# A change to a kernel

A Trainium2 kernel in Tile. Each change is traced through the code before it is run; then its result is given, and at the end why.

## The inputs

From the reference program:

~~~python
D_MODEL = 2048
BATCH = 1
SEQ = 256
DEPTH = 2
CTX_LEN = 256
GRID_W = 64
N_MIXERS = 3
RMS_EPS = 1e-6
F32 = jnp.float32
DN_DK = 128
DN_DV = 128
DN_HK = D_MODEL // 128
DN_HV = 2 * DN_HK
DN_QK = DN_HK * DN_DK
DN_VW = DN_HV * DN_DV
DN_CONV_CH = 2 * DN_QK + DN_VW
DN_CONV_K = 5
DN_CHUNK = 64
DN_PROJ = DN_CONV_CH + DN_VW + 4 * DN_HV
DA_DK = 128
DA_H = D_MODEL // (2 * DA_DK)
DA_QK = 2 * DA_H * DA_DK
DA_VW = DA_H * 2 * DA_DK
DA_PROJ = 2 * DA_QK + 2 * DA_VW
DA_BLOCK = 128
ROPE_THETA = 10000.0
NA_DH = 128
NA_H = D_MODEL // NA_DH
NA_W = NA_H * NA_DH
NA_PROJ = 4 * NA_W
NA_WR = 8
NA_WC = 16
kernel_name = 'hybrid_dit_deltanet_diffattn_natten'
_drawn_inputs = setup_inputs
def setup_inputs(seed: int = 0) -> dict:
    key = jax.random.key(seed)
    ks = iter(jax.random.split(key, 32))
    nrm = lambda shape, scale: jax.random.normal(next(ks), shape, F32) * scale
    n_dn = len(range(0, DEPTH, N_MIXERS))
    n_da = len(range(1, DEPTH, N_MIXERS))
    n_na = len(range(2, DEPTH, N_MIXERS))
    x = nrm((BATCH, SEQ, D_MODEL), 1.0)
    c = nrm((BATCH, D_MODEL), 1.0)
    ctx = nrm((BATCH, CTX_LEN, D_MODEL), 1.0)
    c_ctx = nrm((D_MODEL,), 1.0)
    norm_w = 1.0 + nrm((DEPTH, D_MODEL), 0.02)
    ada_w = nrm((DEPTH, D_MODEL, 3 * D_MODEL), D_MODEL ** -0.5)
    ada_b = nrm((DEPTH, 3 * D_MODEL), 0.02)
    dn_w_in = nrm((n_dn, D_MODEL, DN_PROJ), D_MODEL ** -0.5)
    dn_conv_w = nrm((n_dn, DN_CONV_CH, DN_CONV_K), DN_CONV_K ** -0.5)
    dn_a_log = jnp.log(jax.random.uniform(next(ks), (n_dn, 2, DN_HV), F32, 1.0, 16.0))
    dt = jnp.exp(jax.random.uniform(next(ks), (n_dn, 2, DN_HV), F32, math.log(1e-3), math.log(1e-1)))
    dn_dt_bias = dt + jnp.log(-jnp.expm1(-dt))
    dn_onorm_w = 1.0 + nrm((n_dn, DN_DV), 0.02)
    dn_w_out = nrm((n_dn, DN_VW, D_MODEL), DN_VW ** -0.5)
    da_w_in = nrm((n_da, D_MODEL, DA_PROJ), D_MODEL ** -0.5)
    da_lambda = nrm((n_da, 4, DA_DK), 0.1)
    da_subln_w = 1.0 + nrm((n_da, 2 * DA_DK), 0.02)
    da_w_out = nrm((n_da, DA_VW, D_MODEL), DA_VW ** -0.5)
    na_w_in = nrm((n_na, D_MODEL, NA_PROJ), D_MODEL ** -0.5)
    na_rpb = nrm((n_na, NA_H, 2 * NA_WR - 1, 2 * NA_WC - 1), 0.1)
    na_w_out = nrm((n_na, NA_W, D_MODEL), NA_W ** -0.5)
    final_norm_w = 1.0 + nrm((D_MODEL,), 0.02)
    return {'x': x, 'c': c, 'ctx': ctx, 'c_ctx': c_ctx,
            'norm_w': norm_w, 'ada_w': ada_w, 'ada_b': ada_b,
            'dn_w_in': dn_w_in, 'dn_conv_w': dn_conv_w, 'dn_a_log': dn_a_log, 'dn_dt_bias': dn_dt_bias,
            'dn_onorm_w': dn_onorm_w, 'dn_w_out': dn_w_out,
            'da_w_in': da_w_in, 'da_lambda': da_lambda, 'da_subln_w': da_subln_w, 'da_w_out': da_w_out,
            'na_w_in': na_w_in, 'na_rpb': na_rpb, 'na_w_out': na_w_out,
            'final_norm_w': final_norm_w}
def setup_inputs(seed=0):
    import zlib
    import numpy as np
    out = dict(_drawn_inputs(seed))
    spreads = {}
    factors = {'norm_w': 3.875,
     'dn_onorm_w': 5.545,
     'da_lambda': 7.695,
     'da_subln_w': 8.0,
     'final_norm_w': 2.876}
    for name, (base, spread) in spreads.items():
        noise = np.random.default_rng([zlib.crc32(name.encode()), seed]).standard_normal(out[name].shape)
        drawn = base * np.exp(spread * noise) if base else spread * noise
        out[name] = __import__('jax').numpy.asarray(drawn.astype(out[name].dtype))
    for name, factor in factors.items():
        out[name] = (out[name] * factor).astype(out[name].dtype)
    return out
~~~

## The kernel

This version passes the check below. Parts that the changes do not touch are left out, as marked.

~~~python
import math
from contextlib import ExitStack
import numpy as np
import concourse.bass as bass
import concourse.tile as tile
from concourse import mybir
from concourse._compat import with_exitstack
F32 = mybir.dt.float32
F32R = mybir.dt.float32r
F16 = mybir.dt.float16
BF16 = mybir.dt.bfloat16
AF = mybir.ActivationFunctionType
ALU = mybir.AluOpType
AX = mybir.AxisListType
PSUM = bass.MemoryType.PSUM
DRAM = bass.MemoryType.DRAM
P = 128
# ... lines 18 to 25 stand in the diff
C_ID, C_ONE, C_TRI, C_GA, C_MAIN = 0, 128, 256, 512, 1024
C_LV, C_COS, C_SIN, C_E16, C_END = 1024, 1920, 2176, 2432, 2688
def make_consts():
    c = np.zeros((P, C_END), np.float32)
    j = np.arange(P)[:, None]
    i = np.arange(P)[None, :]
# ... lines 32 to 35 left out
    ga = np.stack([j < i, j > i, j <= i, j >= i], 1)
    c[:, C_GA:C_GA + 4 * P] = np.where(ga, 0.0, -1e30).reshape(P, 4 * P)
# ... lines 38 to 41 left out
    c[:, C_E16:] = np.eye(16, dtype=np.float32).reshape(1, 256)
    t = np.arange(256)
    half = 64
    inv = (np.float32(10000.0) ** (-np.arange(0, half, 2, dtype=np.float32) / np.float32(half))).astype(np.float32)
    ar = (t // 64).astype(np.float32)[:, None] * inv
    ac = (t % 64).astype(np.float32)[:, None] * inv
    ang = np.concatenate([ar, ar, ac, ac], -1).astype(np.float64)
    c[:, C_COS:C_COS + 256] = np.cos(ang).T
    c[:, C_SIN:C_SIN + 256] = np.sin(ang).T * np.where(np.arange(P) % 64 < 32, 1.0, -1.0)[:, None]
    return c
@with_exitstack
def body(ctx, tc, D, d, out):
    nc = tc.nc
    KT = D // P
    G = KT
    HV = 2 * KT
    NB = 4 * HV
    DAH = KT // 2
    NU = 2 * HV
    def pool(name, bufs=1, space=None, side=None, **kw):
# ... lines 62 to 66 left out
    cst = ctx.enter_context(pool("cst"))
    dram = ctx.enter_context(pool("dram", space=DRAM))
    wp = ctx.enter_context(pool("wp", side="right"))
    def mm(o, l, r, start=True, stop=True):
        nc.tensor.matmul(o, l, r, start=start, stop=stop)
    cs = cst.tile([P, C_MAIN], F32, name="cs")
    nc.sync.dma_start(cs, d["consts"][:, :C_MAIN])
    ident = cs[:, C_ID:C_ID + P]
    ones = cs[:, C_ONE:C_ONE + P]
    gam = cs[:, C_GA:C_GA + 4 * P].rearrange("p (s d i) -> p s d i", s=2, d=2)
    mhalf = cst.tile([P, 8], F32, name="mhalf")
    nc.vector.memset(mhalf, -0.5)
    def rsqrt_small(o, i, n, mul, eps, tag="rs_t"):
        tmp = cst.tile([P, 8], F32, name=tag, tag=tag, bufs=2)
        nc.vector.tensor_scalar(tmp[:, :n], i, mul, eps, ALU.mult, ALU.add)
        nc.gpsimd.tensor_tensor(o, tmp[:, :n], mhalf[:, :n], ALU.pow)
    def load_small(name, shape, src, pl=None):
        t = (pl or cst).tile(shape, F32, name=name)
        nc.sync.dma_start(t, src)
        return t
# ... lines 87 to 96 stand in the diff
    nc.vector.tensor_tensor(abw, ab1, nw, ALU.mult)
    shv = [cst.tile([P, KT, 2], F32, name=f"shv{l}") for l in range(2)]
# ... lines 99 to 105 stand in the diff
    def ada_put(l, ct, ps, act=False):
        kind, k = divmod(ct, KT)
        o = (shv, scv, gtv)[kind][l][:, k, :]
        if act:
            sc, bi = (nw[:, l, k:k + 1], abw[:, l, k:k + 1]) if kind == 1 else (1.0, ab[:, l, ct:ct + 1])
            nc.scalar.activation(o, ps, AF.Identity, scale=sc, bias=bi)
        elif kind == 1:
# ... lines 113 to 173 stand in the diff
        e.tensor_tensor(lo, src, hi.bitcast(F32), ALU.subtract)
    dve_lo = [False]
    step_ = [256]
    def w_pieces(src, nm):
# ... lines 178 to 180 left out
        for q in range(n // sub):
            r = raw_tile(src[:, q * sub:(q + 1) * sub], f"{nm}r{q}")
            for e in range(0, sub, ss):
                hi, lo = (wp.tile([P, ss], F32R, tag=f"w{x}", name=f"{nm}{x}{q}{e}", bufs=3) for x in ("hi", "lo"))
                split(hi, lo, r[:, e:e + ss], "dve" if dve_lo[0] and q % 2 == 0 else "pool")
                yield q * sub + e, ss, hi, lo
    def rstd_rows(acc, ntok, ptile, dg):
        nt = ntok // P
        ps = ptile()
        for i in range(nt):
            mm(ps[:, i:i + 1], acc[:, i * P:(i + 1) * P], ones[:, 0:1])
        rt = cst.tile([P, 4], F32, name="rr_t", bufs=2)
        rsqrt_small(rt[:, :nt], ps[:, :nt], nt, 1.0 / D, EPS)
        nc.vector.tensor_tensor(dg[:, :nt], ident.unsqueeze(1).to_broadcast([P, nt, P]),
                                rt[:, :nt].unsqueeze(2).to_broadcast([P, nt, P]), ALU.mult)
# ... lines 196 to 198 left out
    def make_h(x, kt, rrow, l, hhi, hlo, tmp, eng):
        t = tmp.tile([P, T], F32, tag="mh", name=f"mh{l}_{kt}", bufs=2)
        for s, xs in enumerate(x):
            sl = slice(s * 256, (s + 1) * 256)
            eng.tensor_tensor(t[:, sl], xs, rrow[:, sl], ALU.mult)
            nc.scalar.activation(t[:, sl], t[:, sl], AF.Identity,
                                 bias=shv[l][:, kt, s:s + 1], scale=scv[l][:, kt, s:s + 1])
        nc.scalar.copy(hhi[:, kt, :], t)
# ... lines 207 to 213 stand in the diff
    hp = pool("hp", reuse_waits="tile")
    hpool = hp.__enter__()
    hhi = hpool.tile([P, KT, T], F32R, name="hhi")
    hlo = {}
    def hl(kt):
        if kt not in hlo:
            hlo[kt] = hpool.tile([P, T], F32R, tag="hlo", name=f"hlo{kt}", bufs=KT)
        return hlo[kt]
    psm_cm = pool("psm", space=PSUM, reuse_waits="tile")
    psm = psm_cm.__enter__()
    def pt_(tag, bufs):
        return psm.tile([P, T], F32, tag=tag, name=tag, bufs=bufs)
    pj = lambda: pt_("pj", 2)
    tr = lambda: pt_("tr", 1)
    iv = lambda: pt_("iv", 2)
    gq = lambda: pt_("gq", 1)
    def sb():
        return psm.tile([P, 2, 2, P], F32, tag="sb", name="sb", bufs=1)
    def so():
# ... lines 233 to 258 stand in the diff
        for kt in range(1, KT):
            sq = t0.tile([P, T], F32, tag="mh", name=f"sq{kt}", bufs=2)
            nc.scalar.activation(sq, xt[kt], AF.Square)
            nc.vector.tensor_tensor(acc0, acc0, sq, ALU.add)
        rrow0 = t0.tile([P, T], F32, name="rrow0")
        nc.scalar.copy(rrow0, rstd_rows(acc0, T, lambda: so().rearrange("p a b i -> p (a b i)"),
                                         t0.tile([P, 4, P], F32, name="rr_dg0")))
    SK = 2
    EARLY = [("ba", d["wba"], so()), ("k0", d["win"][0, 1], pj()), ("q0", d["win"][0, 0], pj()),
             ("v00", d["win"][0, 2], iv()), ("v01", d["win"][0, 3], iv())]
    if G > 1:
        EARLY.append(("k1", d["win"][1, 1], sb()))
    if NB < P:
        EARLY = EARLY[1:]
    early = {n: (ps if len(ps.shape) == 2 else ps.rearrange("p a b i -> p (a b i)")) for n, _, ps in EARLY}
    np_ = 0
# ... lines 275 to 288 stand in the diff
            w = SK * P
            r = t0.tile([P, w], F32, tag="er", name=f"e{n}r{k0}", bufs=4)
            nc.sync.dma_start(r, src[:, k0 * P:k0 * P + w])
            hi = t0.tile([P, w], F32R, tag="eh", name=f"e{n}h{k0}", bufs=8)
            lo = t0.tile([P, w], F32R, tag="el", name=f"e{n}l{k0}", bufs=8)
            split(hi, lo, r)
            for k in range(SK):
                kt, ks = k0 + k, slice(k * P, (k + 1) * P)
                ps = early[n]
# ... lines 298 to 305 stand in the diff
    e16 = cst.tile([P, 16, 16], F32, name="e16")
    nc.sync.dma_start(e16, d["consts"][:, C_E16:].rearrange("p (j i) -> p j i", j=16))
    fw = load_small("fw", [P, KT], d["fw"])
    onw = load_small("onw", [P, 1], d["onw"])
    sw = load_small("sw", [P, 2], d["sw"])
    lam = load_small("lam", [P, 4], d["lam"])
    onw_h = cst.tile([P, 1], F32, name="onw_h")
    nc.vector.tensor_scalar(onw_h, onw, 0.5, None, ALU.mult)
    sw_h = cst.tile([P, 2], F32, name="sw_h")
    nc.vector.tensor_scalar(sw_h, sw, 0.5 * (1.0 - LAM_INIT), None, ALU.mult)
    def project(src, nm, rhs_hi, rhs_lo, n=T, ps=None, done=None):
        if done in early:
            return early[done]
        if ps is None:
            ps = pj()
        for off, step, hi, lo in w_pieces(src, nm):
# ... lines 322 to 328 left out
    dl_cm = pool("dl", side="right", reuse_waits="tile")
    dl = dl_cm.__enter__()
    zt = dl.tile([P, 1024], F16, name="zt", tag="m16", bufs=4)
    nc.vector.memset(zt, 0.0)
    full = lambda a: a.rearrange("u (j i) -> j u i", i=P)[:P]
    diag = lambda a: bass.AP(tensor=a[:].tensor, offset=a[:].offset, ap=[[16 * P + 16, 64], [P, 16], [1, 16]])
    for i in range(2):
# ... lines 336 to 342 stand in the diff
    eg = dl.tile([P, NCH, 2, HV], F32, name="eg")
    kd = dl.tile([P, NCH, 2, HV], F32, name="kd")
    egl = dl.tile([P, NCH, 2, HV], F32, name="egl")
    def gates():
        class t1:
            @staticmethod
            def tile(shape, dt, name, tag, bufs=2):
                return dl.tile(shape, dt, name="gt_" + name, tag=tag, bufs=dict(at=3, x=1, cy=1, jk=1, y=1, grm=1, gra=1).get(tag, bufs))
        if NB < P:
# ... lines 352 to 354 left out
            nc.vector.tensor_copy(z[:, :, :NB], rb[:, :KT * NB].rearrange("p (k c) -> p k c", c=NB))
# ... lines 356 to 368 left out
        pt = gq()
        for c in range(NCH):
            nc.tensor.transpose(pt[:, c * P:(c + 1) * P], baT[:, c * P:(c + 1) * P], ident)
        ba = t1.tile([P, NCH, 2, 2, HV], F32, name="ba", tag="at")
        nc.vector.tensor_copy(ba.rearrange("p c d k h -> p c (d k h)"),
                              pt.rearrange("p (c x) -> p c x", c=NCH)[:, :, :NB])
        sh = [P, NCH, 2, HV]
        n = NCH * 2 * HV
# ... lines 377 to 381 left out
        wide = lambda a: a.unsqueeze(1).to_broadcast(sh)
        nc.vector.tensor_tensor(t, ba[:, :, :, 1, :], wide(adt[:, 1]), ALU.add)
        nc.scalar.activation(e, t, AF.Abs)
        nc.scalar.activation(e, e, AF.Exp, scale=-1.0)
        nc.vector.tensor_scalar(u, e, 2.0, None, ALU.add)
# ... lines 387 to 390 left out
        for k in (15, 13, 11, 9, 7, 5, 3):
            nc.vector.scalar_tensor_tensor(fl(w), fl(w), 2.0 / k, fl(e), ALU.add, ALU.mult)
        nc.vector.scalar_tensor_tensor(fl(w), fl(w), 2.0, fl(u), ALU.add, ALU.mult)
        nc.vector.scalar_tensor_tensor(fl(w), fl(t), 0.0, fl(w), ALU.max, ALU.add)
        ea = t1.tile([P, 2, HV], F32, name="ea", tag="jk", bufs=1)
        nc.scalar.activation(ea, adt[:, 0], AF.Exp)
# ... lines 397 to 405 left out
        for c in range(NCH):
            p3 = (gq, sp)[c % 2]()
            for dd in range(2):
                mm(p3[:HV, dd * P:(dd + 1) * P], g[:, c, dd, :], cs[:, C_TRI + dd * P:C_TRI + (dd + 1) * P])
            r = t1.tile([HV, 2, P], F32, name="gr", tag="y", bufs=1)
            nc.scalar.copy(r.rearrange("p d i -> p (d i)"), p3[:HV, :2 * P])
            nc.sync.dma_start(gc_d[c].rearrange("(d h) i -> h d i", d=2), r)
        nc.vector.tensor_copy(t, ba[:, :, :, 0, :])
        nc.scalar.activation(e, t, AF.Exp, scale=-1.0)
        nc.vector.tensor_scalar(e, e, 1.0, None, ALU.add)
# ... lines 416 to 424 left out
    def conv_silu(ps, ci, nm):
        y = dl.tile([P, 2, 256], F32, tag="cy", name=f"cy{nm}", bufs=1)
        pv = ps.rearrange("p (s t) -> p s t", s=2)
        w = lambda k: convw[:, ci, k:k + 1]
        nc.scalar.activation(y, pv, AF.Copy, scale=w(2))
        for k in (0, 1, 3, 4):
# ... lines 431 to 433 left out
            nc.vector.scalar_tensor_tensor(y[:, :, ys], pv[:, :, xs], w(k), y[:, :, ys], ALU.mult, ALU.add)
        yf = y.rearrange("p s t -> p (s t)")
        th = dl.tile([P, T], F32, tag="th", name=f"th{nm}", bufs=2)
        nc.scalar.activation(th, yf, AF.Tanh, scale=0.5)
        return yf, th
    def silu2(o, th, y):
        nc.vector.scalar_tensor_tensor(o, th, 1.0, y, ALU.add, ALU.mult)
# ... lines 441 to 443 left out
    class Res:
        def __init__(self, n):
            self.free = n
# ... lines 447 to 449 left out
    res = {k: Res(n) for k, n in dict(pj=2, th=2, kT=3, qT=3, v=3, sz0=2,
                                      sz1=2, gq=1, m=4, uf=8, at=3).items()}
    class Drive:
# ... lines 453 to 455 left out
        def add(self, prio, gen, lat=0.0):
            self.live.append([prio, self.now + lat, gen, None])
        def set(self, *k, lat=0.0):
            ev(*k).at = self.now + lat
        def ok(self, x):
# ... lines 461 to 463 left out
            if isinstance(w, tuple):
                return res[w[0]].free >= w[1]
            return x[1] <= self.now
        def step(self, x):
            if isinstance(x[3], tuple):
                res[x[3][0]].free -= x[3][1]
# ... lines 470 to 473 left out
            elif isinstance(r, Event) or isinstance(r[0], str):
# ... lines 475 to 489 left out
    dr = Drive()
    LX = 1.8
    def free(k, n=1, lat=0.0):
        if lat:
            dr.add(0, later(k, n), lat)
        else:
            res[k].free += n
# ... lines 497 to 500 left out
    def post_k(g, ps):
        nm = f"g{g}k"
        yield ("th", 1)
        y, th = conv_silu(ps, KT + g, nm)
# ... lines 505 to 516 left out
        jk = dl.tile([P, P], F32, tag="jk", name=f"jk{g}", bufs=1)
# ... lines 518 to 531 left out
    def post_q(g, ps):
        nm = f"g{g}q"
# ... lines 534 to 536 left out
        rq = dl.tile([P, 4], F32, tag="rq", name=f"rq{g}", bufs=3)
        y, th = conv_silu(ps, g, nm)
# ... lines 539 to 558 left out
        th = dl.tile([P, T], F32, tag="th", name=f"zth{g}{h}", bufs=2)
        nc.scalar.activation(th, ps, AF.Tanh, scale=0.5)
# ... lines 561 to 573 left out
        y, th = conv_silu(ps, 2 * KT + 2 * g + h, f"g{g}v{h}")
# ... lines 575 to 588 left out
    def filler():
# ... lines 590 to 592 left out
        for kind, g in seq:
# ... lines 594 to 596 left out
            nm = f"g{g}{kind}"
# ... lines 598 to 634 left out
    def block_inv(g, half, m16):
        par = half
        nm = f"{g}{half}"
# ... lines 638 to 640 left out
        X = dl.tile([64, 16, 16], F32, tag="bX", name=f"bX{nm}", bufs=1)
        Y = dl.tile([64, 16, 16], F32, tag="bY", name=f"bY{nm}", bufs=1)
        pr = dl.tile([64, 16, 16], F32, tag="bP", name=f"bP{nm}", bufs=1)
# ... lines 644 to 658 left out
    def stream_m():
        for g in range(G):
            yield ev("kT", g)
            kT = sts[g]["kT"]
            for half in range(2):
# ... lines 664 to 668 left out
                nm = f"{g}{half}"
# ... lines 670 to 689 left out
    def stream_lev(p):
        yield ev("conv", 0, "v0")
        yield ev("conv", 0, "v1")
        for g in range(G):
            for half in range(2):
# ... lines 695 to 709 left out
                for n in range(4, 7):
# ... lines 711 to 717 left out
                    pu = iv()
                    for u in range(4):
                        mm(pu[:, u * P:(u + 1) * P], R[:, u], U[:, u])
                    if last:
                        uf = dl.tile([P, 4, P], F16, tag="uf", name=f"uf{g}{c}", bufs=8)
                        nc.scalar.copy(uf, quad(pu))
                        st.setdefault("uf", {})[c] = uf
                        yield 0.22, 1.5 * LX
                        dr.set("uf", g, c)
                    else:
                        U2 = t16("U")
                        pt = iv()
# ... lines 730 to 732 left out
                        nc.scalar.copy(Tm, quad(pt))
                        nc.scalar.copy(U, quad(pu))
                        yield 0.43, 30 / 10
    def stream_at():
        for g in range(G):
# ... lines 738 to 741 left out
            for half in range(2):
                yield ("at", 2)
                yield ("gq", 1)
                pg = gq()
# ... lines 746 to 751 left out
                    at = dl.tile([P, 4, P], F32, tag="at", name=f"at{g}{c}", bufs=3)
                    scaled(at, gr, pg[:, k * P:(k + 1) * P], g, c)
                    st["at"][c] = at
                dr.set("at", g, half, lat=8.0 * LX)
                free("gq", 1, 14)
                yield 0.44, 8.0 * LX
    def stream_b():
        if "k1" in early:
            yield ev("conv", 1, "k")
        for g in range(G):
# ... lines 762 to 765 left out
            for half in range(2):
# ... lines 767 to 771 left out
                free("m")
                free("uf", 2)
                free("v")
                free("at", 2)
                dr.add(2, chain_fin(g, half, O))
            free("kT")
            free("qT")
    def steps_b(g, t, half, st, S, O):
# ... lines 780 to 789 left out
        if t < 3:
            kx = vec("kx")
            for dd in range(2):
                nc.gpsimd.tensor_tensor(kx[:, dd], ktok[:, cd[dd]].unsqueeze(1).to_broadcast([P, 2, P]),
                                        kd[:, cd[dd], dd, 2 * g:2 * g + 2].unsqueeze(2).to_broadcast([P, 2, P]),
# ... lines 795 to 806 left out
        nc.scalar.copy(fl(yb), fl(y))
        if t > 0:
# ... lines 809 to 811 left out
            for dd, h in DH:
                c = cd[dd] % 2
                if t == 2:
                    nc.scalar.activation(O[:, c, h], o1[:, c, h], AF.Copy, scale=col(eg, dd, h))
                else:
                    nc.vector.scalar_tensor_tensor(O[:, c, h], o1[:, c, h], col(eg, dd, h), O[:, c, h],
                                                   ALU.mult, ALU.add)
# ... lines 819 to 825 left out
        nc.scalar.copy(fl(x0), fl(b))
# ... lines 827 to 838 left out
        nc.vector.tensor_tensor(fl(x), fl(x0), fl(b), ALU.add)
# ... lines 840 to 852 left out
        at = st["at"]
# ... lines 854 to 856 left out
        if t == 0:
            nc.scalar.copy(fl(O), fl(o0))
# ... lines 859 to 861 left out
    def chain_fin(g, half, O):
        c0 = 2 * half
        st = sts[g]
        yield ev("rq", g)
        for h in range(2):
# ... lines 867 to 873 stand in the diff
                                     accum_out=ss[:, c, h:h + 1])
        f = dl.tile([P, 2, 2], F32, tag="f", name=f"f{g}{c0}", bufs=2)
        rsqrt_small(f.rearrange("p a b -> p (a b)"), ss.rearrange("p a b -> p (a b)"), 4, 1.0 / P, EPS, "rs_f")
        nc.vector.tensor_tensor(f, f, rq[:, c0:c0 + 2].unsqueeze(2).to_broadcast([P, 2, 2]), ALU.mult)
        for c in range(2):
            for h in range(2):
                nc.scalar.activation(O[:, c, h], O[:, c, h], AF.Copy, scale=f[:, c, h:h + 1])
        yield 0.0, 18
        pt = so()
        for c in range(2):
            for h in range(2):
                nc.tensor.transpose(pt[:, h, c], O[:, c, h], ident)
        for h in range(2):
            sl = slice(c0 * P, (c0 + 2) * P)
            nc.vector.scalar_tensor_tensor(sz[h][:, sl], pt[:, h].rearrange("p c i -> p (c i)"), onw_h[:, 0:1],
                                           sz[h][:, sl], ALU.mult, ALU.mult)
        yield 0.87, 1.0
        if half == 1:
# ... lines 892 to 917 stand in the diff
    HH = HV // 2
    ya_cm = pool("ya")
    ya = ya_cm.__enter__()
    class Heads:
        def __init__(self, lo):
            self.lo, self.got = lo, {}
        def __getitem__(self, i):
            if i not in self.got:
                rs = raw_tile(yd[self.lo + i], f"yr{self.lo + i}")
                hi, l = (ya.tile([P, T], F32R, tag=f"y{x}{i}", name=f"y{x}{self.lo + i}") for x in "hl")
                split(hi, l, rs, "dve")
                self.got[i] = hi, l
            return self.got[i]
    def wout_tile(ps, src, nm, ys, n, first, last):
        cnt = 0
        tot = src.shape[1] // P
        for off, step, hi, lo in w_pieces(src, nm):
# ... lines 935 to 945 left out
    for ct in range(KT):
        ps = pj()
        wout_tile(ps, d["wout"][0, ct], f"woA{ct}", yA, T, True, True)
        x = dl.tile([P, T], F32, tag="th", name=f"xb{ct}", bufs=2)
        nc.sync.dma_start(x, d["xT"][:, ct, :])
        for s in range(2):
# ... lines 952 to 958 stand in the diff
    xl = xlp.tile([P, KT, 256], F32, name="xl")
    xc_cm = pool("xcp", side="right")
    xcp = xc_cm.__enter__()
    xc = xcp.tile([P, KT, 256], F32, name="xc")
    acc1 = xcp.tile([P, T], F32, name="acc1")
    yB = Heads(HH)
    for ct in range(KT):
        nc.sync.dma_start(xc[:, ct], xs_d[ct, :, 0:256])
        nc.sync.dma_start(xl[:, ct], xs_d[ct, :, 256:512])
        ps = pj()
        wout_tile(ps, d["wout"][1, ct], f"woB{ct}", yB, T, True, True)
        for s, xx in enumerate((xc, xl)):
            sl = slice(s * 256, (s + 1) * 256)
            nc.vector.scalar_tensor_tensor(xx[:, ct], ps[:, sl], gtv[0][:, ct, s:s + 1], xx[:, ct], ALU.mult, ALU.add)
            if ct == 0:
                nc.scalar.activation(acc1[:, sl], xx[:, ct], AF.Square)
            else:
# ... lines 976 to 982 stand in the diff
    h2 = h2_cm.__enter__()
    hhi2 = h2.tile([P, KT, T], F32R, name="hhi2")
    hlo2 = h2.tile([P, KT, T], F32R, name="hlo2")
    hal = lambda kt: hlo2[:, kt, :]
    rrow1 = xcp.tile([P, T], F32, name="rrow1")
    nc.scalar.copy(rrow1, rstd_rows(acc1, T, tr, xcp.tile([P, 4, P], F32, name="rr_dg1")))
    for kt in range(KT):
# ... lines 990 to 996 left out
    def pl(tag, bufs):
        return psl.tile([P, T], F32, tag=tag, name=tag, bufs=bufs)
    plm = pl("sm", 1)
    lp = cst.tile([P, 2], F32, name="lp")
# ... lines 1001 to 1003 left out
    le = cst.tile([P, 2], F32, name="le")
    nc.scalar.activation(le, plm[:, :2], AF.Exp)
    nlam = cst.tile([P, 1], F32, name="nlam")
# ... lines 1007 to 1018 left out
    def rope(ps, sl, nm):
        o = l1.tile([P, 256], F32, tag="ro", name=f"ro{nm}", bufs=2)
        tt = l1.tile([P, 256], F32, tag="rt", name=f"rt{nm}", bufs=2)
# ... lines 1022 to 1025 left out
        nc.vector.tensor_tensor(o, o, tt, ALU.add)
# ... lines 1027 to 1031 left out
    def pair(shape, tag, nm, bufs):
        return [l1.tile(shape, F32R, tag=tag + x, name=nm + x, bufs=bufs) for x in "hl"]
    for p in range(NP_):
        v = pair([P, 4, 512], "lv", f"lv{p}", 1)
        pvs = [pl("pj", 4) for _ in range(4)]
# ... lines 1037 to 1041 left out
                    mm(pvs[tt], hhi2[:, kt, ts_], hi, kt == 0, False)
                    mm(pvs[tt], hhi2[:, kt, ts_], lo, False, False)
                    mm(pvs[tt], hlo2[:, kt, ts_], hi, False, kt == KT - 1)
        for tt in range(4):
# ... lines 1046 to 1052 stand in the diff
                ps = project(d["daw"][1, 2 * dh + j], f"dk{dh}{j}", hah, hal, T, pl("pj", 4))
                kh, kl = pair([P, T], "kT", f"kT{dh}{j}", 2)
                split(kh[:, 0:256], kl[:, 0:256], ps[:, 0:256], "dve")
                split(kh[:, 256:512], kl[:, 256:512], rope(ps, slice(256, 512), f"k{dh}{j}"), "dve")
                kT.append((kh, kl))
            for j in range(2):
                ps = project(d["daw"][0, 2 * dh + j], f"dq{dh}{j}", hlh, hll, 256, pl("pj", 4))
                qT.append(pair([P, 256], "qT", f"qT{dh}{j}", 3))
                split(*qT[j], rope(ps, slice(0, 256), f"q{dh}{j}"), "dve")
            for j in range(2):
                ps = project(d["daw"][2, 2 * dh + j], f"dg{dh}{j}", hlh, hll, 256, pl("pj", 4))
                th = l1.tile([P, 256], F32, tag="lth", name=f"lth{dh}{j}", bufs=2)
                nc.scalar.activation(th, ps[:, :256], AF.Tanh, scale=0.5)
                nc.vector.scalar_tensor_tensor(sg[:, j], th, 1.0, ps[:, :256], ALU.add, ALU.mult)
            on = []
            for qt in range(2):
                es = l1.tile([P, 2], F32, tag="es", name=f"es{dh}{qt}", bufs=2)
                pe = []
                for j in range(2):
                    pS = pl("at", 3)
                    mm3(pS, [x[:, qt * P:(qt + 1) * P] for x in qT[j]], kT[j])
                    mx = l1.tile([P, 1], F32, tag="mx", name=f"mx{dh}{qt}{j}", bufs=2)
                    nc.vector.tensor_reduce(mx, pS, AX.X, ALU.max)
                    nc.vector.tensor_scalar(mx, mx, -(P ** -0.5), None, ALU.mult)
                    e = l1.tile([P, T], F32, tag="pe", name=f"pe{dh}{qt}{j}", bufs=3)
                    nc.scalar.activation(e, pS, AF.Exp, bias=mx, scale=P ** -0.5, accum_out=es[:, j:j + 1])
                    pe.append(e)
                rc = l1.tile([P, 2], F32, tag="rc", name=f"rc{dh}{qt}", bufs=2)
                nc.vector.reciprocal(rc, es)
                nc.vector.tensor_tensor(rc[:, 1:2], rc[:, 1:2], nlam, ALU.mult)
                nc.scalar.activation(pe[1], pe[1], AF.Copy, scale=rc[:, 1:2])
                nc.vector.scalar_tensor_tensor(pe[0], pe[0], rc[:, 0:1], pe[1], ALU.mult, ALU.add)
                pT = pl("at", 3)
                for kk in range(4):
                    nc.tensor.transpose(pT[:, kk * P:(kk + 1) * P], pe[0][:, kk * P:(kk + 1) * P], ident)
                aT = pair([P, T], "aT", f"aT{dh}{qt}", 1)
                split(*aT, pT, "dve")
                po = pl("at", 3)
# ... lines 1091 to 1093 left out
                jk = l1.tile([P, 256], F32, tag="ljk", name=f"ljk{dh}{qt}", bufs=1)
                ss = l1.tile([P, 1], F32, tag="lss", name=f"lss{dh}{qt}", bufs=2)
                nc.scalar.activation(jk, po[:, :256], AF.Square, accum_out=ss)
                f = l1.tile([P, 1], F32, tag="lf", name=f"lf{dh}{qt}", bufs=2)
                rsqrt_small(f, ss, 1, 1.0 / 256, 1e-5)
                o = l1.tile([P, 256], F32, tag="lo", name=f"lo{dh}{qt}", bufs=2)
                nc.scalar.activation(o, po[:, :256], AF.Copy, scale=f)
                on.append(o)
            pT = pl("at", 3).rearrange("p (j q i) -> p j q i", j=2, q=2)
            for qt in range(2):
                for j in range(2):
                    nc.tensor.transpose(pT[:, j, qt], on[qt][:, j * P:(j + 1) * P], ident)
            for j in range(2):
                y = l1.tile([P, 256], F32, tag="ly", name=f"ly{dh}{j}", bufs=2)
                nc.vector.scalar_tensor_tensor(y, pT[:, j].rearrange("p q i -> p (q i)"), sw_h[:, j:j + 1], sg[:, j],
                                               ALU.mult, ALU.mult)
                split(yh2[:, 2 * dh + j], yl2[:, 2 * dh + j], y, "dve")
    ys = [(yh2[:, k], yl2[:, k]) for k in range(KT)]
    accf = l1.tile([P, 256], F32, name="accf")
    for ct in range(KT):
        ps = pl("pj", 4)
        wout_tile(ps, d["dawo"][ct], f"dwo{ct}", ys, 256, True, True)
        nc.vector.scalar_tensor_tensor(xl[:, ct], ps[:, :256], gtv[1][:, ct, 1:2], xl[:, ct], ALU.mult, ALU.add)
        if ct == 0:
            nc.scalar.activation(accf, xl[:, ct], AF.Square)
        else:
            sq = l1.tile([P, 256], F32, tag="lth", name=f"sqf{ct}", bufs=2)
            nc.scalar.activation(sq, xl[:, ct], AF.Square)
            nc.vector.tensor_tensor(accf, accf, sq, ALU.add)
        nc.vector.tensor_scalar(xl[:, ct], xl[:, ct], fw[:, ct:ct + 1], None, ALU.mult)
    rrf = l1.tile([P, 256], F32, name="rrf")
    nc.scalar.copy(rrf, rstd_rows(accf, 256, lambda: pl("sm", 1),
                                  l1.tile([P, 4, P], F32, tag="pe", name="rr_dg2", bufs=3)))
    OQ = max(1, KT // 8)
    for i, q in enumerate(range(0, KT, OQ)):
        eng = nc.gpsimd if i % 3 == 1 else nc.vector
        xo = xl[:, q:q + OQ]
        eng.tensor_tensor(xo, xo, rrf.unsqueeze(1).to_broadcast([P, OQ, 256]), ALU.mult)
# ... lines 1132 to 1136 left out
def layout(inp):
    c_ = np.ascontiguousarray
    x = inp["x"][0]
    D = x.shape[1]
    KT = D // P
    HV = 2 * KT
    a = {}
# ... lines 1144 to 1150 stand in the diff
    a["convw"] = c_(inp["dn_conv_w"][0].reshape(4 * KT, P, 5).transpose(1, 0, 2))
    a["onw"] = c_(inp["dn_onorm_w"][0].reshape(P, 1))
    a["sw"] = c_(inp["da_subln_w"][0].reshape(2, P).T)
    a["lam"] = c_(inp["da_lambda"][0].T)
    a["adt"] = c_(np.stack([inp["dn_a_log"][0], inp["dn_dt_bias"][0]], 0).reshape(1, 4 * HV))
# ... lines 1156 to 1168 stand in the diff
    for g in range(KT):
        for i, n in enumerate((g, KT + g, 2 * KT + 2 * g, 2 * KT + 2 * g + 1, 4 * KT + 2 * g, 4 * KT + 2 * g + 1)):
            win[g, i] = t[n]
    a["win"] = win
    a["wba"] = c_(wi[:, 6 * D:].reshape(KT, P, 4 * HV).transpose(1, 0, 2).reshape(P, KT * 4 * HV))
    wo = inp["dn_w_out"][0]
    a["wout"] = np.stack([wtiles(wo[:D]), wtiles(wo[D:])], 0)
    dw = inp["da_w_in"][0]
    a["daw"] = np.stack([wtiles(dw[:, i * D:(i + 1) * D]) for i in (0, 1, 3)], 0)
    dv = dw[:, 2 * D:3 * D]
    a["dav"] = c_(dv.reshape(KT // 4, 4, P, D // 512, 512).transpose(3, 0, 2, 1, 4).reshape(D // 512, KT // 4, P, 2048))
    a["dawo"] = wtiles(inp["da_w_out"][0])
    a["consts"] = make_consts()
    return a, D
def build(nc, arrays, D):
    d = {n: nc.dram_tensor(f"in_{n}_dram", a.shape, mybir.dt.from_np(a.dtype), kind="ExternalInput").ap()
         for n, a in arrays.items()}
    out = nc.dram_tensor("out_0_dram", (P, D // P, 256), F32, kind="ExternalOutput").ap()
    with tile.TileContext(nc, schedule_with_timeline_sim=True) as tc:
        body(tc, D, d, out)
def kernel(**inputs):
    import concourse.bacc as bacc
    from concourse.bass_utils import run_bass_kernel_spmd
    inp = {k: np.asarray(v) for k, v in inputs.items()}
    arrays, D = layout(inp)
    nc = bacc.Bacc("TRN2", target_bir_lowering=False, num_devices=1)
    build(nc, arrays, D)
    r = run_bass_kernel_spmd(nc, [{f"in_{n}_dram": a for n, a in arrays.items()}], core_ids=[0])
    o = r.results[0]["out_0_dram"]
    return np.ascontiguousarray(o.transpose(1, 0, 2).reshape(D, 256).T)[None]
~~~

## The check

Each version is built for the chip and then run in the instruction-level simulator with its race detector on. The run must end, and the outputs must be finite and agree with the reference within bounds. A version can fail by a data race, a semaphore race, a deadlock, NaN or inf, wrong values, a read of memory that it has not written, or a refusal by the build. The simulator fills memory that was never written with NaN and refuses most reads of bytes that still belong to an earlier tile. Tile gives a tile its slot at its first write; tiles of one tag take their slots in the order in which the code first writes them, while other ready work may be reordered; a deadlock over slots is found when the kernel is built.

## Change 1, to the kernel above

~~~diff
--- before.py
+++ after.py
@@ -18,8 +18,6 @@
 T = 512
 NCH = 4
 US = 129 * P
-def ada_engine(kp, kind, KT):
-    return "PPDDPDDDPDDPDDDP"[(2 * kp + kind) * 16 // KT]
 EPS = 1e-6
 LAM_INIT = 0.8 - 0.6 * math.exp(-0.3)
 ORDER = ((0, 1, 2, 3), (1, 0, 3, 2))
@@ -87,10 +85,14 @@
     cT = load_small("cT", [P, KT, 2], d["cT"])
     nw = load_small("nw", [P, 2, KT], d["nw"])
     ab = load_small("ab", [P, 2, 3 * KT], d["ab"])
-    sc2 = cst.tile([P, KT, 2], F32, name="sc2")
-    nc.scalar.activation(sc2, cT, AF.Tanh, scale=0.5)
-    nc.vector.scalar_tensor_tensor(sc2, sc2, 1.0, cT, ALU.add, ALU.mult)
-    nc.vector.tensor_scalar(sc2, sc2, 0.5, None, ALU.mult)
+    sc2 = cst.tile([P, KT, 32], F32, name="sc2")
+    nc.vector.memset(sc2, 0.0)
+    cth = cst.tile([P, KT, 2], F32, name="cth")
+    nc.scalar.activation(cth, cT, AF.Tanh, scale=0.5)
+    nc.vector.scalar_tensor_tensor(cth, cth, 1.0, cT, ALU.add, ALU.mult)
+    nc.vector.tensor_scalar(sc2[:, :, 0:2], cth, 0.5, None, ALU.mult)
+    sel4 = cst.tile([P, 2], F32, name="sel4")
+    nc.vector.tensor_reduce(sel4, ident.rearrange("p (j s) -> p s j", s=32)[:, :2, :], AX.X, ALU.add)
     ab1 = cst.tile([P, 2, KT], F32, name="ab1")
     nc.vector.tensor_scalar(ab1, ab[:, :, KT:2 * KT], 1.0, None, ALU.add)
     abw = cst.tile([P, 2, KT], F32, name="abw")
@@ -99,7 +101,7 @@
     scv = [cst.tile([P, KT, 2], F32, name=f"scv{l}") for l in range(2)]
     gtv = [cst.tile([P, KT, 2], F32, name=f"gtv{l}") for l in range(2)]
     def raw_tile(src, nm):
-        r = wp.tile([P, 512], F32, tag="raw", name=nm, bufs=4)
+        r = wp.tile([P, 512], F32, tag="raw", name=nm, bufs=3)
         n = src.shape[1]
         nc.sync.dma_start(r[:, :n], src)
         return r
@@ -113,61 +115,24 @@
             nc.vector.tensor_scalar(o, ps, ab1[:, l, k:k + 1], nw[:, l, k:k + 1], ALU.add, ALU.mult)
         else:
             nc.vector.tensor_scalar(o, ps, ab[:, l, ct:ct + 1], None, ALU.add)
-    NK = min(1024, D)
-    NQ = D // NK
-    def ada_part(l, ct, q, cr, acc, NK):
-        r = wp.tile([P, NK], F32, tag="ra", name=f"aw{l}_{ct}_{q}", bufs=2)
-        nc.sync.dma_start(r, d["adaw"][l, ct, :, q * NK:(q + 1) * NK])
-        for s in range(2):
-            pr = wp.tile([P, NK], F32, tag="rp", name=f"rp{l}_{ct}_{q}{s}", bufs=1)
-            nc.gpsimd.tensor_tensor(pr, r, cr[:, s], ALU.mult)
-            nc.scalar.activation(pr, pr, AF.Copy, accum_out=acc[:, s, q:q + 1])
-    def ada_fin(l, ct, acc):
-        m = cst.tile([P, 2], F32, name=f"am{l}_{ct}", tag="am", bufs=2)
-        nc.vector.tensor_reduce(m, acc, AX.X, ALU.add)
-        ada_put(l, ct, m)
-    def ada_row(l, ct, crow):
-        acc = cst.tile([P, 2, NQ], F32, name=f"aa{l}_{ct}", tag="aa", bufs=5)
-        r = t0.tile([P, D], F32, tag="ar", name=f"ar{ct}", bufs=6)
-        nc.sync.dma_start(r, d["adaw"][l, ct])
-        for q in range(NQ):
-            rq = r[:, q * NK:(q + 1) * NK]
-            for s in range(2):
-                a, cr = acc[:, s, q:q + 1], crow[:, s, q]
-                jk = t0.tile([P, NK], BF16, name=f"aj{l}_{ct}_{q}{s}", tag="aj", bufs=1)
-                nc.vector.tensor_tensor_reduce(jk, rq, cr, 1.0, 0.0, ALU.mult, ALU.add, a)
-        ada_fin(l, ct, acc)
-    def ada_late(lcs):
-        for _ in ada_pieces(lcs):
-            pass
-    def ada_pieces(lcs):
-        NK = 256
-        NQ = D // NK
-        accs = {lc: cst.tile([P, 2, NQ], F32, name=f"al{lc[0]}_{lc[1]}", tag="al", bufs=5) for lc in lcs}
-        for q in range(NQ):
-            yield
-            cr = wp.tile([P, 2, NK], F32, name=f"cr{lcs[0]}{q}", tag="cr", bufs=2)
-            for s in range(2):
-                nc.sync.dma_start(cr[:, s], sc_d[s:s + 1, q * NK:(q + 1) * NK].to_broadcast([P, NK]))
-            for lc in lcs:
-                ada_part(*lc, q, cr, accs[lc], NK)
-        for lc in lcs:
-            ada_fin(*lc, accs[lc])
-    def ada_pair(kp, kind, ps):
-        HK = KT // 2
+    def ada_load(l, pr, pl, tag, bufs):
+        W = 8 * P
+        for q in range(2 * D // W):
+            r = pl.tile([P, W], F32, tag=tag, name=f"ar{l}_{pr}{q}", bufs=bufs)
+            o = q * W % D
+            nc.sync.dma_start(r, d["adaw"][l, pr, q * W // D, :, o:o + W])
+            for k in range(W // 256):
+                yield r[:, k * 256:(k + 1) * 256]
+    def ada_pair(l, pr, rs, ps, pl):
+        for kt, r in enumerate(rs):
+            j = 32 * (kt % 4)
+            mm(ps[j:j + 32, :256], sc2[:, kt, :], r, kt < 4, kt >= KT - 4)
+        row = pl.tile([P, 256], F32, tag="arow", name=f"arow{l}_{pr}", bufs=1)
+        nc.scalar.copy(row, ps[:, :256])
         for hf in range(2):
-            ct = kind * KT + 2 * kp + hf
-            r = t0.tile([P, D], F32, tag="ar", name=f"ar{ct}", bufs=6)
-            nc.sync.dma_start(r, d["adaw"][0, ct])
-            for k in range(HK):
-                mm(ps[:2, :256], sc2[:, hf * HK + k, :], r[:, k * 256:(k + 1) * 256],
-                   hf + k == 0, hf == 1 and k == HK - 1)
-        row = t0.tile([2, 256], F32, tag="arow", name=f"arow{kp}{kind}", bufs=2)
-        nc.scalar.copy(row, ps[:2, :256])
+            mm(ps[:, 256 + 2 * hf:258 + 2 * hf], row[:, hf * P:(hf + 1) * P], sel4)
         for hf in range(2):
-            nc.tensor.transpose(ps[:, 256 + 2 * hf:258 + 2 * hf], row[:, hf * P:(hf + 1) * P], ident[:2, :2])
-        for hf in range(2):
-            ada_put(0, kind * KT + 2 * kp + hf, ps[:, 256 + 2 * hf:258 + 2 * hf], True)
+            ada_put(l, 2 * pr + hf, ps[:, 256 + 2 * hf:258 + 2 * hf], True)
     def split(hi, lo, src, lo_eng="pool"):
         nc.scalar.copy(hi, src)
         e = nc.gpsimd if lo_eng == "pool" else nc.vector
@@ -207,7 +172,6 @@
         nc.vector.tensor_tensor(hlo(kt), t, hhi[:, kt, :].bitcast(F32), ALU.subtract)
     yd = dram.tile([HV, P, T], F32, name="yd")
     xs_d = dram.tile([KT, P, T], F32, name="xs_d")
-    sc_d = dram.tile([2, D], F32, name="sc_d")
     mb_d = [dram.tile([8, US], F16, name=f"mb_d{i}") for i in range(2)]
     tu_d = [[dram.tile([8, US], F16, name=f"tu_d{i}{j}") for j in range(2)] for i in range(2)]
     gc_d = dram.tile([NCH, NU, P], F32, name="gc_d")
@@ -233,26 +197,12 @@
         return psm.tile([P, 2, 2, P], F32, tag="so", name="so", bufs=1)
     t0_cm = pool("t0")
     t0 = t0_cm.__enter__()
-    rc = t0.tile([2, D], F32, tag="ar", name="rc", bufs=6)
-    nc.sync.dma_start(rc, d["crow"])
-    crow = t0.tile([P, 2, NQ, NK], F32, name="crow")
-    crf = crow.rearrange("p s q k -> p s (q k)")
+    HKT = KT // 2
     with tc.high_priority():
-        ada_pair(0, 0, gq())
         xt = [hpool.tile([P, T], F32, tag="hlo", name=f"xt{kt}", bufs=KT) for kt in range(KT)]
+        ada_pair(0, 0, ada_load(0, 0, t0, "ar", 12), gq(), t0)
         for kt in range(KT):
             nc.sync.dma_start(xt[kt], d["xT"][:, kt])
-        sel = t0.tile([2, 2, P], F32, name="sel")
-        nc.vector.tensor_scalar(sel, ident[:2, :2].unsqueeze(2).to_broadcast([2, 2, P]), 0.5, None, ALU.mult)
-        for w in range(0, D, 512):
-            cw = rc[:, w:w + 512]
-            cth = t0.tile([2, 512], F32, tag="mh", name=f"cth{w}", bufs=2)
-            nc.scalar.activation(cth, cw, AF.Tanh, scale=0.5)
-            nc.vector.scalar_tensor_tensor(cw, cth, 1.0, cw, ALU.add, ALU.mult)
-            for s_ in range(2):
-                pc = (pj, iv)[s_]()
-                mm(pc, sel[:, s_], cw)
-                nc.scalar.copy(crf[:, s_, w:w + 512], pc)
     with tc.high_priority():
         acc0 = t0.tile([P, T], F32, name="acc0")
         nc.scalar.activation(acc0, xt[0], AF.Square)
@@ -275,14 +225,10 @@
     for k0 in range(0, KT, SK):
         with tc.high_priority():
             for kind in range(2):
-                if k0 + kind == 0:
-                    np_ += 1
-                elif ada_engine(k0 // 2, kind, KT) == "P":
-                    ada_pair(k0 // 2, kind, (gq, tr)[np_ % 2]())
-                    np_ += 1
-                else:
-                    for kt in range(k0, k0 + 2):
-                        ada_row(0, kind * KT + kt, crow)
+                if k0 + kind:
+                    pr = kind * HKT + k0 // 2
+                    ada_pair(0, pr, ada_load(0, pr, t0, "ar", 12), (gq, tr)[np_ % 2](), t0)
+                np_ += 1
             for kt in range(k0, k0 + 2):
                 make_h((xt[kt][:, 0:256], xt[kt][:, 256:512]), kt, rrow0, 0, hhi, hl, t0, nc.gpsimd)
         for n, src, _ in EARLY:
@@ -298,8 +244,6 @@
                 mm(ps, hi[:, ks], hhi[:, kt, :], kt == 0, False)
                 mm(ps, hi[:, ks], hl(kt), False, False)
                 mm(ps, lo[:, ks], hhi[:, kt, :], False, kt == KT - 1)
-    tc.keep_in_program_order(nc.scalar.dma_start(sc_d.rearrange("s k -> (s k)").unsqueeze(0),
-                                                 crow[0:1].rearrange("p s q k -> p (s q k)")))
     t0_cm.__exit__(None, None, None)
     lv = cst.tile([P, 3, P], F32, name="lv")
     nc.sync.dma_start(lv, d["consts"][:, C_LV + 4 * P:C_LV + 7 * P].rearrange("p (l i) -> p l i", l=3))
@@ -336,7 +280,8 @@
         for j in range(2):
             nc.sync.dma_start(full(tu_d[i][j]), zt.rearrange("p (u i) -> p u i", u=8))
     convw = load_small("convw", [P, 4 * KT, 5], d["convw"], dl)
-    adt = load_small("adt", [P, 2, 2, HV], d["adt"].to_broadcast([P, NB]).rearrange("p (k d h) -> p k d h", k=2, d=2), dl)
+    adt = dl.tile([P, 2, 2, HV], F32, name="adt", tag="bP", bufs=1)
+    nc.sync.dma_start(adt, d["adt"].to_broadcast([P, NB]).rearrange("p (k d h) -> p k d h", k=2, d=2))
     hh = lambda kt: hhi[:, kt, :]
     beta = dl.tile([P, NCH, 2, HV], F32, name="beta")
     gct = dl.tile([P, NCH, 2, HV], F32, name="gct")
@@ -867,7 +812,7 @@
             yield ev("sz", g, h)
         rq, sz = st["rq"], st["sz"]
         ss = dl.tile([P, 2, 2], F32, tag="ss", name=f"ss{g}{c0}", bufs=2)
-        jk = dl.tile([P, P], F32, tag="jko", name=f"jko{g}{c0}", bufs=1)
+        jk = dl.tile([P, P], F32, tag="jk", name=f"jko{g}{c0}", bufs=1)
         for c in range(2):
             for h in range(2):
                 nc.scalar.activation(jk, O[:, c, h], AF.Square, scale=rq[:, c0 + c:c0 + c + 1],
@@ -892,26 +837,19 @@
             for h in range(2):
                 nc.sync.dma_start(yd[2 * g + h], sz[h])
                 free(f"sz{h}")
-    def stream_ada(lcs, dt):
-        for i in range(0, len(lcs), 4):
-            for _ in ada_pieces(lcs[i:i + 4]):
-                yield 0.0, dt
-    NM_ = 24 * KT // 16
-    late = [(0, ct) for ct in range(2 * KT, 3 * KT)] + [(1, ct) for ct in range(2 * KT)]
-    late, late_w = late[:NM_], late[NM_:]
-    late_1 = [(1, ct) for ct in range(2 * KT, 3 * KT)]
-    def spread(lcs, i, n, b):
-        bs = [lcs[k:k + b] for k in range(0, len(lcs), b)]
-        for k, x in enumerate(bs):
-            if k * n // len(bs) == i:
-                ada_late(x)
+    def stream_ada():
+        for l, pr in [(0, 2 * HKT + i) for i in range(HKT)] + [(1, i) for i in range(3 * HKT)]:
+            yield ("gq", 1)
+            ada_pair(l, pr, ada_load(l, pr, dl, "ar", 2), gq(), dl)
+            free("gq", 1, 6)
+            yield 2.5, 25.0
     sts = {g: {} for g in range(G)}
     dr.add(1, stream_b())
     for p in range(2):
         dr.add(1.5, stream_lev(p))
     dr.add(5, stream_at())
     dr.add(6, stream_m())
-    dr.add(7, stream_ada(late, 30), 60.0)
+    dr.add(3, stream_ada(), 60.0)
     dr.add(9, filler())
     dr.run()
     hp.__exit__(None, None, None)
@@ -952,7 +890,6 @@
             sl = slice(s * 256, (s + 1) * 256)
             nc.vector.scalar_tensor_tensor(x[:, sl], ps[:, sl], gtv[0][:, ct, s:s + 1], x[:, sl], ALU.mult, ALU.add)
         nc.sync.dma_start(xs_d[ct], x)
-        spread(late_w, ct, 2 * KT - 4, 4)
     dl_cm.__exit__(None, None, None)
     xl_cm = pool("xlp", side="right")
     xlp = xl_cm.__enter__()
@@ -976,7 +913,6 @@
                 sq = xcp.tile([P, 256], F32, tag="sq1", name=f"sq{ct}{s}", bufs=2)
                 nc.scalar.activation(sq, xx[:, ct], AF.Square)
                 nc.vector.tensor_tensor(acc1[:, sl], acc1[:, sl], sq, ALU.add)
-        spread(late_w, KT + ct, 2 * KT - 4, 4)
     ya_cm.__exit__(None, None, None)
     step_[0] = 512
     h2_cm = pool("h2")
@@ -1046,7 +982,6 @@
             split(v[0][:, tt], v[1][:, tt], pvs[tt], "dve")
         for hd in range(2):
             dh = 2 * p + hd
-            spread(late_1, dh, KT // 2, 4)
             qT, kT = [], []
             sg = l1.tile([P, 2, 256], F32, tag="sg", name=f"sg{dh}", bufs=2)
             for j in range(2):
@@ -1144,7 +1079,6 @@
     xa = np.concatenate([inp["ctx"][0], x], 0)
     a["xT"] = c_(xa.T.reshape(KT, P, T).transpose(1, 0, 2))
     a["cT"] = c_(np.stack([inp["c_ctx"], inp["c"][0]], 1).reshape(KT, P, 2).transpose(1, 0, 2))
-    a["crow"] = c_(np.stack([inp["c_ctx"], inp["c"][0]], 0))
     a["nw"] = c_(inp["norm_w"].reshape(2, KT, P).transpose(2, 0, 1))
     a["ab"] = c_(inp["ada_b"].reshape(2, 3 * KT, P).transpose(2, 0, 1))
     a["fw"] = c_(inp["final_norm_w"].reshape(KT, P).T)
@@ -1156,13 +1090,8 @@
     def wtiles(w):
         k, n = w.shape
         return c_(w.reshape(k // P, P, n // P, P).transpose(2, 1, 0, 3).reshape(n // P, P, k))
-    a["adaw"] = np.stack([w.T.reshape(3 * KT, P, D) for w in inp["ada_w"]], 0)
-    t = inp["ada_w"][0].reshape(2, KT // 2, P, 3 * KT // 2, 2 * P).transpose(3, 0, 2, 1, 4).reshape(3 * KT // 2, 2, P, D)
-    for kp in range(KT // 2):
-        for kind in range(2):
-            if ada_engine(kp, kind, KT) == "P":
-                c0 = kind * KT + 2 * kp
-                a["adaw"][0, c0:c0 + 2] = t[c0 // 2]
+    a["adaw"] = np.stack([w.reshape(2, KT // 2, P, 3 * KT // 2, 2 * P).transpose(3, 0, 2, 1, 4)
+                          .reshape(3 * KT // 2, 2, P, D) for w in inp["ada_w"]], 0)
     wi = inp["dn_w_in"][0]
     t = wtiles(wi[:, :6 * D])
     win = np.empty((KT, 6, P, D), np.float32)
~~~

### Trace

1. Hunks in order.
- `ada_engine` removed.
- `sc2` grows to [128, 16, 32], zeroed, silu in columns 0:2; new `cth`, `sel4` in `cst`.
- Tag `raw` goes from 4 to 3 slots.
- Old ada helpers replaced by `ada_load` (tag `ar`, [128, 1024]) and a new `ada_pair` (four PSUM quadrants, tag `arow` bufs 1, `sel4` matmuls).
- `sc_d` removed.
- `rc`, `crow`, `sel` removed; first pair uses `gq()`, `ar` with 12 slots in `t0`.
- Early loop: every pair through `ada_pair`, banks `gq`/`tr`.
- DMA into `sc_d` removed.
- `adt` moves to tag `bP`, bufs 1.
- `jko` tile moves to tag `jk`, bufs 1.
- `stream_ada` runs 32 pairs in `dl` under resource `gq`, priority 3.
- Three `spread` calls removed.
- Layout: `crow` dropped, `adaw` becomes [2, 24, 2, 128, 2048].

2. Layout against loads. `reshape(2, 8, P, 24, 256).transpose(3, 0, 2, 1, 4)` gives [pr, half, p, k, 256]: input row half·1024 + k·128 + p, output column pr·256 + c. In `ada_load`, W = 1024 and q runs 0..3. `q * W // D` gives 0, 0, 1, 1 and `o` gives 0, 1024, 0, 1024. Each q yields 4 slices. So kt = 0 is (half 0, k 0), kt = 5 is (half 0, k 5), kt = 15 is (half 1, k 7). That equals row block kt of `cT`, so `sc2[:, kt, :]` meets the right weights.

3. Values of `sc2` and `sel4`. `cth` = (tanh(c/2) + 1)·c, times 0.5, is silu; columns 2..31 hold the memset zeros. For `sel4`, the view is [p, s, j] with column j·32 + s, s in 0..1, summed over j. So `sel4[p, s]` = 1 exactly where p mod 32 = s. Both are VectorE ops on fp32 SBUF tiles, written under their own names before the first matmul reads them.

4. Can the accumulation groups clear one another's bits? `j = 32 * (kt % 4)`: kt 0, 4, 8, 12 write partitions 0:32; kt 3, 7, 11, 15 write 96:128. `kt < 4` gives each quadrant one start, `kt >= 12` one stop. The Trainium skill, "PSUM — Partial Sum Buffer", states that a first matmul clears bits only on the quadrants it writes, and that groups in different quadrants of a bank are independent. It also allows different column tiles to use one bank at once, warning only about different row tiles. Every matmul here has K = 128 from partition 0, a single row tile. M = 32 fills a quadrant, so no inactive partition gains a stale bit.

5. Is an output at partition 96 legal? The Trainium skill, "TensorE: Matmul & The Clock Gate", puts column tiles at output partitions 32j:32j+32 for 0/32/64/96 and measures a 4×4 packing. It also carries a remark that quadrant 3 of an xbus table has a hardware bug. Operand shapes are lhsT [128, 32], rhs [128, 256], out [32, 256] fp32, inside one bank. By the stated tile rule the operand is allowed; the remark remains a risk of refusal.

6. The fold. `nc.scalar.copy(row, ps[:, :256])` reads all 128 partitions, all written in step 4; rows other than 32j and 32j+1 are zero. Then `mm(ps[:, 256 + 2 * hf:258 + 2 * hf], row[:, hf * P:(hf + 1) * P], sel4)` gives out[m, s] = sum over j of row[32j + s, hf·128 + m], the four partial sums added. The start for hf = 1 clears bits, not data, so columns 256:258 survive for `ada_put`. These matmuls depend on `row`, hence follow the copy. ct = 2·pr + hf covers columns pr·256 + hf·128: pr 0 gives ct 0, 1; pr 8 gives 16, 17 (kind 1); pr 23 gives 46, 47.

7. Coverage of `shv`, `scv`, `gtv`. Early: pr 0 first, then kind·8 + k0/2, so pr 0..15 of layer 0, each before its `make_h`. `np_` counts 0..15; k0 = 0, kind 1 takes `tr`, k0 = 2, kind 0 takes `gq`. The early accumulators hold `so`, `pj`, `iv`, `sb`, leaving both banks free. The stream covers layer 0 pr 16..23 (`gtv[0]`) and layer 1 pr 0..23. `dr.run()` precedes the first printed read of `gtv[0]` in the `woA` loop; the loop body of `run` is left out.

8. Sharing `gq` in the stream. `ada_pair` is a plain call, so its `gq()` tile is written and fully read between `yield ("gq", 1)` and `free("gq", 1, 6)`. `stream_at` takes the same resource before `pg = gq()`. `gates` uses `gq()` too; where it is called, and whether it yields, is left out. The `ar` tiles with 2 slots: q = 2 needs the slot of q = 0, released after matmuls kt 0..3, which precede it in code. `arow` is released by the two fold matmuls. No cycle forms from these lines.

9. Tag `bP` for `adt`. `adt` is [128, 128] fp32, 512 B per partition; `pr` is 1024 B, so the slot stays 1024 B. `adt` is written first and holds the slot until its printed reads in `gates`: `wide(adt[:, 1])` and `AF.Exp` of `adt[:, 0]`. Could `pr` be needed before those reads? `block_inv` takes `m16`, and `gates` produces `beta` and the decay terms; its printed inputs are `baT`, `adt` and constants, none from `block_inv`. So the reads complete and `pr` gets the slot. The call site of `gates` and any further `adt` reader are left out.

10. Tag `jk` for `jko`. The tile() call, four writes and no yield lie together in `chain_fin`; it is never read. Other users are `ea` in `gates` and `jk{g}` in `post_k`, whose uses (lines 518 to 531) are left out. A yield between two writes of `jk{g}` would place `jko` behind a later write; a cycle would also need that write to depend on `ss`. Nothing printed shows such a dependence. Shapes match at 512 B.

11. Tag `raw` with 3 slots. In `w_pieces` each `r` is consumed by `split` within its trip of q; in `Heads` `rs` is split at once. At most one `r` plus one `rs` are open in code order, under 3.

12. Space. `t0`: `ar` stays 48 KiB (12 × 4 against 6 × 8), `crow` (16 KiB) goes, `arow` shrinks. During `dl`: added `ar` 8192, `arow` 1024, `sc2` 1920, `cth` and `sel4` about 160, total 11296 B. Removed: `raw` 2048, `ra` 2048, `rp` 1024, `cr` 4096, `jko` 512, `adt` 512, `aa`/`al`/`am` some 540, total about 10780 B. Net growth is under 1 KiB; the absolute total cannot be formed from the printed lines.

13. Removed waits. The `sc_d` write and its readers go together; `crow`, `sel`, `NK`, `NQ` have no printed user left. PSUM access from ScalarE and TensorE is on one tile per bank, ordered by tile dependencies.

14. Weighing. No printed line yields a certain fault. Possible ones, in order met: refusal for space or for the partition-96 output, then a slot deadlock on `bP` or `jk` in unseen lines. The riskiest new access is `mm(ps[j:j + 32, :256], sc2[:, kt, :], r, kt < 4, kt >= KT - 4)`, closed by `kt < 4` giving one start per quadrant and by the zeroed `sc2` filling all 128 partitions. The version is expected to pass.

Verdict before the run: it passes the check (chance of passing: 66 in 100).

### Result

The version passed the check. It also gave the right result on a Trainium2 chip.

## Why change 1 passed

A near version deadlocked:

~~~text
DeadlockException: Deadlock detected!
Tile bY01_2210 (needed by I-2215, InstTensorCopy from kernel.py::592) is waiting for a slot of tag 'bY' of pool 'dl' (bufs=1); all of that tag's slots are held by bY00_1905.
Tile ar0_162_2110 (needed by I-2111, InstDMACopy from kernel.py::123) is waiting for a slot of tag 'ar' of pool 'dl' (bufs=2); all of that tag's slots are held by ar0_160_2098, ar0_161_2104.
Tile gt_ea_1475 (needed by I-1476, InstActivation from kernel.py::341) is waiting for a slot of tag 'jk' of pool 'dl' (bufs=1); all of that tag's slots are held by adt_1438.
[cut]
~~~

From that version to this one:

~~~diff
--- before.py
+++ after.py
@@ -281,5 +281,5 @@
             nc.sync.dma_start(full(tu_d[i][j]), zt.rearrange("p (u i) -> p u i", u=8))
     convw = load_small("convw", [P, 4 * KT, 5], d["convw"], dl)
-    adt = dl.tile([P, 2, 2, HV], F32, name="adt", tag="jk", bufs=1)
+    adt = dl.tile([P, 2, 2, HV], F32, name="adt", tag="bP", bufs=1)
     nc.sync.dma_start(adt, d["adt"].to_broadcast([P, NB]).rearrange("p (k d h) -> p k d h", k=2, d=2))
     hh = lambda kt: hhi[:, kt, :]
~~~

The weak place was the slot borrowed by `adt`. The near version gave it `tag="jk", bufs=1`. In `gates`, `ea = t1.tile([P, 2, HV], F32, name="ea", tag="jk", bufs=1)` is first written by `nc.scalar.activation(ea, adt[:, 0], AF.Exp)`, which also reads `adt`. That instruction needs the one `jk` slot, and `adt` frees it only after that same read. The message names the pair: `gt_ea_1475`, needed by I-1476, waits for tag `jk`, held by `adt_1438`. The `bY` and `ar` waits in the message are likely downstream of the stalled `gates`.

The rule comes from the check's description and the message: a tile takes its slot at its first write and keeps it until its last access. So with one slot, an instruction's input and output cannot be two different tiles of one tag.

`tag="bP"` keeps it right. The other printed tenant is `pr` in `block_inv`, and no printed reader of `adt` is shown to write a `bP` tile or to take a result of `block_inv`. Before the change `adt` came from `load_small` with a slot of its own.

The four-quadrant accumulation holds through `kt < 4`, one start per quadrant; the Trainium skill, "PSUM — Partial Sum Buffer", states that groups in different quadrants of a bank are independent. The chip run agreed with the reference.

The trace in hindsight. Step 9 decided it, listing the readers of `adt` against `pr`; steps 4 and 6 closed the accumulation.

Step 10 is false in "Shapes match at 512 B": `ea` is [128, 2, 32] fp32, 256 B per partition; `jk` and `jko` are 512 B.

Steps 7, 8, 9 and 10 rested on left-out lines, and step 12 had no total. The result settles space, the partition-96 output, and the slot order on `bP`, `jk`, `gq`, `ar` and `raw`.

To carry over. When a tile is moved onto an existing tag with `bufs=1` to save SBUF, list every instruction that reads or writes it and check that none reads or writes another tile of that tag, or waits on one first written later.
